# A change to a kernel

A Trainium2 kernel in raw Bass. Each change is traced through the code before it is run; then its result is given, and at the end why.

## The inputs

From the reference program:

~~~python
D_MODEL = 1024
BATCH = 1
SEQ = 256
DEPTH = 2
D_MIX = D_MODEL
HEAD_DIM = 64
M_WIDTH = D_MIX // 2
M_HEAD_DIM = 128
M_HEADS = M_WIDTH // M_HEAD_DIM
M_CHUNK = 64
CONV_W = 4
B_WIDTH = D_MIX // 4
B_HEADS = B_WIDTH // HEAD_DIM
MOBA_BLOCK = 256
MOBA_TOPK = 3
N_WIDTH = D_MIX // 4
N_HEADS = N_WIDTH // HEAD_DIM
CMP_LEN = 32
CMP_STRIDE = 16
CMP_HIDDEN = 128
SEL_BLOCK = 64
SEL_TOPK = 16
WINDOW = 512
Q_BLOCK = 64
D_FF = 4 * D_MODEL
ROPE_THETA = 500000.0
ROT_DIM = HEAD_DIM // 4
NORM_EPS = 1e-6
NEG = -1e30
BIG = 1e9
SPLITS = ((M_WIDTH,) * 4 + (M_HEADS, M_HEADS)
          + (B_WIDTH,) * 3
          + (N_WIDTH,) + (HEAD_DIM,) * 6
          + (3 * N_HEADS,))
D_IN = sum(SPLITS)
SPLIT_POINTS = tuple(int(v) for v in np.cumsum(SPLITS)[:-1])
GRID_W = 64
CTX_LEN = 256
N_MIXERS = 2
N_HEADS_2 = 8
N_KV_HEADS = 2
HEAD_DIM_2 = D_MODEL // N_HEADS_2
KV_REP = N_HEADS_2 // N_KV_HEADS
QKV_DIM = (N_HEADS_2 + 2 * N_KV_HEADS) * HEAD_DIM_2
Q_BLOCK_2 = 128
N_MOD = 6
def setup_inputs(seed=0):
    out = dict(first_inputs(seed))
    for name, value in second_inputs(seed + 1).items():
        if name != "x":
            out[name + "_2"] = value
    return out
def setup_inputs(seed=0):
    import zlib
    import numpy as np
    out = dict(_drawn_inputs(seed))
    spreads = {}
    factors = {'m_norm': 5.06,
     'moba_qk_norm': 8.0,
     'nsa_q_norm': 8.0,
     'nsa_k_norm': 8.0,
     'cmp_pe': 8.0,
     'norm_mix': 3.067,
     'ctx_2': 4.45,
     'norm1_gain_2': 8.0,
     'norm2_gain_2': 8.0,
     'q_norm_gain_2': 8.0,
     'k_norm_gain_2': 8.0,
     'attn_sinks_2': 8.0}
    for name, (base, spread) in spreads.items():
        noise = np.random.default_rng([zlib.crc32(name.encode()), seed]).standard_normal(out[name].shape)
        drawn = base * np.exp(spread * noise) if base else spread * noise
        out[name] = __import__('jax').numpy.asarray(drawn.astype(out[name].dtype))
    for name, factor in factors.items():
        out[name] = (out[name] * factor).astype(out[name].dtype)
    return out
~~~

## The kernel

This version passes the check below. Parts that the changes do not touch are left out, as marked.

~~~python
from contextlib import ExitStack
import numpy as np
import concourse.bass as bass
from concourse import mybir
P = 128
F32 = mybir.dt.float32
U32 = mybir.dt.uint32
ALU = mybir.AluOpType
ACT = mybir.ActivationFunctionType
AX = mybir.AxisListType.X
D = 1024
KT = D // P
S = 256
NT = S // P
DEPTH = 2
# ... lines 16 to 18 left out
MW, MH, MD = 512, 4, 128
HD = 64
NG = 22
# ... lines 22 to 27 left out
CMP_H = 128
H2, KV2, HD2 = 8, 2, 128
# ... lines 30 to 35 stand in the diff
    parts = {}
    i = np.arange(P)
# ... lines 38 to 49 left out
    half = HD2 // 2
# ... lines 51 to 59 left out
    sel = np.zeros((P, 4, P))
    for h in range(4):
        sel[h, h] = 1.0
# ... lines 63 to 65 left out
    at = 0
# ... lines 67 to 71 left out
class Lane:
    def __init__(self, sem):
        self.sem, self.n, self.steps, self.seen = sem, 0, [], {}
    def waits(self, after):
        need = {}
        todo = list(after)
        while todo:
            a = todo.pop()
            if a is None:
                continue
            if isinstance(a, list):
                todo += a
                continue
            sem, v = a
            key = id(sem)
            if self.seen.get(key, 0) < v and (key not in need or need[key][1] < v):
                need[key] = (sem, v)
        for key, (_, v) in need.items():
            self.seen[key] = v
        return list(need.values())
    def do(self, fn, *after):
        self.n += 1
        self.steps.append((fn, self.waits(after), self.sem, 1))
        return (self.sem, self.n)
    def dma(self, count, out, in_, *after, scattered=False):
        count.n += 16
        self.steps.append((lambda e: e.dma_start(out, in_, allow_slow_non_contiguous=scattered), self.waits(after), count.sem, 16))
        return (count.sem, count.n)
    def play(self, e):
        for fn, waits, sem, by in self.steps:
# ... lines 102 to 107 stand in the diff
class Turns:
    def __init__(self, bufs):
        self.bufs, self.free, self.i = bufs, [[] for _ in bufs], 0
    def take(self):
        i = self.i % len(self.bufs)
        self.i += 1
        free, self.free[i] = self.free[i], None
        assert free is not None, "a buffer is taken before its last reader is known"
        return i, self.bufs[i], free
    def done(self, i, *counts):
        self.free[i] = list(counts)
# ... lines 119 to 125 stand in the diff
    def sem(self):
        self.used += 1
        return self.sems[self.used - 1]
    def count(self):
        return Count(self.sem())
    def play_pool(self, e):
        self.pool.play(e)
        if self.soft:
            for c in self.soft:
                e.wait_ge(c.sem, c.n)
            e.dma_reset()
    def run(self):
        with self.nc.Block() as block:
            block.sync(lambda e: self.sp.play(e))
            block.scalar(lambda e: self.act.play(e))
            block.vector(lambda e: self.dve.play(e))
            block.gpsimd(self.play_pool)
            block.tensor(lambda e: self.pe.play(e))
        self.nc.all_engine_barrier(sems_to_clear=range(self.sems[0].num, self.sems[self.used - 1].num + 1))
class Stream:
    def __init__(self, st, ring, plan):
        self.st, self.ring, self.plan = st, ring, plan
        self.counts = [st.count() for _ in ring]
        self.short = st.count()
        if any(len(p) > 2 for p in plan):
            st.soft.append(self.short)
        self.loaded, self.asked, self.at = [], 0, 0
        for _ in ring:
            self.load()
# ... lines 155 to 166 left out
    def take(self):
        self.at += 1
        return self.loaded[self.at - 1]
    def done(self, *counts):
        self.load(*counts)
def mm_group(pairs):
    def fn(e):
        last = None
        for out, terms in pairs:
# ... lines 176 to 181 stand in the diff
        last = None
# ... lines 183 to 188 stand in the diff
        return lambda e: e.tensor_scalar(out, a, s1, None, op0)
    return lambda e: e.tensor_scalar(out, a, s1, s2, op0, op1)
def tt(out, a, b, op):
    return lambda e: e.tensor_tensor(out, a, b, op)
def stt(out, a, s, b, op0, op1):
    return lambda e: e.scalar_tensor_tensor(out=out, in0=a, scalar=s, in1=b, op0=op0, op1=op1)
# ... lines 195 to 198 left out
def cp(out, a):
    return lambda e: e.tensor_copy(out, a)
def af(out, a, func, bias=None, scale=1.0, acc=None):
    def fn(e):
        kw = {} if acc is None else {"accum_out": acc}
        if bias is not None:
            kw["bias"] = bias
        return e.activation(out, a, func, scale=scale, **kw)
    return fn
def flat(ap, pattern, **kw):
    return ap.rearrange(pattern, **kw)
def wide(ap, shape, *axes):
    for a in axes:
# ... lines 212 to 221 stand in the diff
def sigmoid_of(st, out, a, *after):
    t = st.dve.do(ts(out, a, -EXP_MAX, None, ALU.max), *after)
# ... lines 224 to 226 left out
def first_block(st, sb, A, C, x, ring, l):
    pe, dve, act, pool, sp = st.pe, st.dve, st.act, st.pool, st.sp
    at = lambda name: A[name][bass.DynSlice(l, 1)]
    ident = C("ident")
    chunk = lambda w, c0, n: (lambda slot: slot[:, 0:KT * n].rearrange("p (k n) -> p k n", k=KT),
                              w.rearrange("o (k p) n -> p (o k) n", p=P)[:, :, c0:c0 + n])
    w_in, w_out, w1, w2 = at("w_in"), at("w_out"), at("w_ff1"), at("w_ff2")
    nat_w = [(NAT0 - 8, 476), (NAT0 - 8 + 476, 476), (NAT0 - 8 + 952, NAT + 8 - 952)]
    plan = [chunk(w_in, 0, 512), chunk(w_in, 512, 512), chunk(w_in, 1024, 512), chunk(w_in, 1536, 512)]
# ... lines 236 to 243 left out
    hT = sb["hT"]
# ... lines 245 to 250 left out
    QN = arena[:, 0:3072].rearrange("p (t s d) -> p t s d", t=NT, d=HD)
    QT = arena[:, 3072:6144].rearrange("p (s n) -> p s n", n=S)
# ... lines 253 to 263 left out
    par = st.count()
# ... lines 265 to 278 left out
    cols = sb["cols"]
    i, ps, free = st.ps.take()
# ... lines 281 to 289 left out
        ss, rs = sm(NT), sm(NT)
        a = [act.do(af(hn[:, t, :], x[:, t, :], ACT.Square, acc=ss[:, t:t + 1]), *after) for t in range(NT)]
        r = rms_scale(st, rs, ss, D, NT, C("m05")[:, 0:NT], a)
        ready = []
# ... lines 294 to 305 left out
        w, landed = ws.take()
        last = []
        for half in range(2):
# ... lines 309 to 324 left out
    def natural(out, w, landed, c0, n, off=0):
        i, ps, free = st.ps.take()
# ... lines 327 to 329 left out
    w, landed = ws.take()
    i, ps, t = natural(None, w, landed, 0, MW)
# ... lines 332 to 335 left out
    w, landed = ws.take()
    i, ps, t = natural(None, w, landed, 0, MW)
# ... lines 338 to 343 left out
    w, landed = ws.take()
    gi, gps, free = st.ps.take()
    gates = pe.do(mm_group([(gps[0:MH, 0, g * S:(g + 1) * S], [(w[:, k, g * MH:(g + 1) * MH], hT[:, k, :]) for k in range(KT)])
                            for g in range(2)]), landed, ready_h, free)
    i, ps, t = natural(None, w, landed, 8, 468)
# ... lines 349 to 353 left out
        w, landed = ws.take()
        n = nat_w[c + 1][1]
        i, ps, t = natural(None, w, landed, 0, n)
# ... lines 357 to 373 left out
    i, ps, free = st.ps.take()
# ... lines 375 to 381 left out
    bi, bps, free = st.ps.take()
    sel = C("sel").rearrange("p (h m) -> p h m", h=4)
# ... lines 384 to 406 left out
        i, ps, free = st.ps.take()
# ... lines 408 to 422 left out
    scr = sq[:, 0:NT * MW].rearrange("p (t n) -> p t n", t=NT)
# ... lines 424 to 433 left out
    rs = sm(NT * NG)
# ... lines 435 to 461 left out
    have_QT = []
    for q in range(6):
        i, ps, free = st.ps.take()
# ... lines 465 to 471 left out
        for half in range(2):
# ... lines 473 to 477 left out
    w, landed = ws.take()
    i, ps, free = st.ps.take()
# ... lines 480 to 488 left out
    i, ps, free = st.ps.take()
# ... lines 490 to 501 left out
    i, ps, free = st.ps.take()
# ... lines 503 to 507 left out
    i, ps, free = st.ps.take()
# ... lines 509 to 527 left out
    i, ps, free = st.ps.take()
# ... lines 529 to 532 left out
    i, ps, free = st.ps.take()
# ... lines 534 to 542 left out
    bufs = Turns([attn[:, 0:3072], attn[:, 3072:6144]])
    bufs.free = [[roped, mixed[0], hidden], [roped, mixed[0], hidden]]
# ... lines 545 to 585 left out
    ready = []
    for t in range(NT):
        i, ps, free = st.ps.take()
# ... lines 589 to 596 left out
        w, landed = ws.take()
        i, ps, t = natural(None, w, landed, 0, 512)
        ws.done(t)
        xv = x[:, :, c * 512:(c + 1) * 512]
        added = dve.do(tt(xv, xv, ps[:, :, :], ALU.add), t, ready)
# ... lines 602 to 606 left out
        w, landed = ws.take()
        i, ps, free = st.ps.take()
# ... lines 609 to 618 left out
    acc = (p0, p1)
    for c in range(8):
        w, landed = ws.take()
        def fn(e, c=c, w=w):
            for f in range(4):
                for t in range(NT):
                    for half in range(2):
# ... lines 626 to 631 stand in the diff
        xv = x[:, tl, :].rearrange("p (b n) -> p b n", b=2)
        fin = dve.do(tt(xv, xv, acc[tl][:, :, :], ALU.add), t)
    return fin
def in_turn(steps, width):
    waiting, running = list(steps), []
    while waiting or running:
        while waiting and len(running) < width:
            running.append(waiting.pop(0))
        for g in list(running):
            try:
# ... lines 642 to 657 stand in the diff
        used[0] += n
        return small[:, used[0] - n:used[0]]
    par = st.count()
    crow, gains, qkg, sub, sink = sb["crow"], sb["gains"], sb["qkg"], sb["sub"], sb["sink"]
# ... lines 662 to 668 left out
    have = act.dma(par, sub[:, 0:2, :], A["peer_sub_keys_2"][layer].rearrange("a k d -> k a d"))
    bias = Turns([(b, st.count()) for b in (sb["brow"][:, j, :] for j in range(3))])
    ws = Stream(st, sb["ring"], plan)
    i, ps, free = st.ps.take()
# ... lines 673 to 676 left out
    have_sub = dve.do(cp(sub[:, 2:4, :].rearrange("p a n -> p (a n)"), ps[:, 0, P:3 * P]), t)
    st.ps.done(i, have_sub)
    sg = sm(16)
    t = sigmoid_of(st, sg, cT, e)
# ... lines 681 to 687 stand in the diff
            b = act.dma(count, brow, A["ada_b_2"][layer:layer + 1, (first + c) * 512:(first + c + 1) * 512].to_broadcast([2, 512]), bfree, *after)
            i, ps, free = st.ps.take()
            t = pe.do(mm_group([(ps[0:2, 0, :], [(c_of[:, :, k], w[:, k, :]) for k in range(KT)])]), landed, have_c, free)
            ws.done(t)
            mi, mrow, mfree = mrows.take()
            e = dve.do(tt(mrow, ps[0:2, 0, :], brow, ALU.add), t, b, mfree, *after)
# ... lines 694 to 708 stand in the diff
        ss, rs = sm(4), sm(4)
        a = [act.do(af(H[:, g, :], xs[g], ACT.Square, acc=ss[:, g:g + 1]), *after) for g in tiles]
        n = len(tiles)
        r = rms_scale(st, rs[:, 0:n], ss[:, 0:n], D, n, C("m05")[:, 0:n], a)
        ready = []
        for g in tiles:
            t = dve.do(stt(H[:, g, :], xs[g], rs[:, g:g + 1], mod[:, g // 2, 1, :], ALU.mult, ALU.mult), r, made)
            t = dve.do(tt(H[:, g, :], H[:, g, :], mod[:, g // 2, 0, :], ALU.add), t)
            ready.append(transpose_H(g, t))
        return ready
    def transpose_H(g, *after):
        i, ps, free = st.ps.take()
# ... lines 721 to 724 left out
    def project(w, landed, tiles, after):
        i, ps, free = st.ps.take()
        t = pe.do(mm_group([(ps[:, j, :], [(hT[:, k, g * P:(g + 1) * P], w[:, k, :]) for k in range(KT)])
# ... lines 728 to 740 stand in the diff
            st.ps.done(i, e)
            have_Y.append(e)
# ... lines 743 to 749 stand in the diff
            y = Y[:, g, h0 * HD2:(h0 + nh) * HD2]
            scr = QT[:, :].rearrange("p h n -> p (h n)")[:, 0:nh * HD2]
            t = dve.do(tt(scr, y, y, ALU.mult), have_Y, normed)
            t = dve.do(red(r[:, j * nh:(j + 1) * nh], scr.rearrange("p (h d) -> p h d", d=HD2), ALU.add), t)
            normed = [t]
        t = rms_scale(st, r, r, HD2, len(tiles) * nh, C("m05")[:, 0:len(tiles) * nh], t)
        if h0 == 0:
            t = dve.do(ts(r, r, HD2 ** -0.5, None, ALU.mult), t)
        for j, g in enumerate(tiles):
            y = Y[:, g, h0 * HD2:(h0 + nh) * HD2].rearrange("p (h d) -> p h d", d=HD2)
            a = dve.do(tt(y, y, wide(r[:, j * nh:(j + 1) * nh], [P, nh, HD2], 2), ALU.mult), t)
            a = dve.do(tt(y, y, qkg[:, gain:gain + 1, :].to_broadcast([P, nh, HD2]), ALU.mult), a, have)
# ... lines 762 to 768 stand in the diff
            tab = lambda name: wide(C(name)[:, g * 64 + a * 32:g * 64 + a * 32 + 32], [P, 10, 32], 1)
# ... lines 770 to 773 left out
            v = dve.do(tt(ta[3], y2, tab("cos2"), ALU.mult))
# ... lines 775 to 790 stand in the diff
    stat = sm(12)
    done = {g: [] for g in q_tiles}
# ... lines 793 to 796 left out
        mx, den, ex = (stat[:, 4 * j + a:4 * j + a + 1] for a in range(3))
        i, ps, free = st.ps.take()
        a = pe.do(mm_group([(ps[:, 0, 0:nk], [(QT[:, h, g * P:(g + 1) * P], QT[:, H2 + h // 4, lo:4 * P])])]), have_QT, free)
        src = ps[:, 0, 0:nk]
# ... lines 801 to 817 left out
        i, ps, free = st.ps.take()
# ... lines 819 to 822 left out
        i, ps, free = st.ps.take()
# ... lines 824 to 831 left out
    ready = [transpose_H(g, done[g]) for g in q_tiles]
    prod = Turns([bufs[:, 0:1024].rearrange("p (t n) -> p t n", t=2), bufs[:, 1024:2048].rearrange("p (t n) -> p t n", t=2)])
    all_done = [x_ for g in q_tiles for x_ in done[g]]
    prod.free = [all_done, all_done]
    res = []
    for c in range(2):
        w, landed = ws.take()
        for g in q_tiles[::2]:
# ... lines 840 to 847 left out
            prod.done(bi, e)
# ... lines 849 to 858 stand in the diff
        w, landed = ws.take()
# ... lines 860 to 903 stand in the diff
ALL = 1 << 20
class LoopLane(Lane):
    def waits(self, after):
        flatten, todo = [], list(after)
        while todo:
            a = todo.pop(0)
            if isinstance(a, list):
                todo = a + todo
            elif a is not None:
                flatten.append(a)
        best = {}
        for a in flatten:
            key = (id(a[0]), len(a) == 3)
            if self.seen.get(key, 0) < a[1] and (key not in best or best[key][1] < a[1]):
                best[key] = a
        now = {key[0] for key in [*self.seen, *best] if not key[1]}
        best = {key: a for key, a in best.items() if not (key[1] and key[0] in now)}
        for key, a in best.items():
            self.seen[key] = a[1]
        return list(best.values())
    def play_turn(self, e, f, per_turn, go):
        for fn, waits, sem, by in self.steps:
# ... lines 926 to 929 left out
            for w, v in zip(waits, values):
                e.wait_ge(w[0], v)
            fn(e).then_inc(sem, by)
def weights(st, rt, g, *after):
    dve, act = st.dve, st.act
    dots, w, z1, z2 = rt["dots"], rt["w"], rt["z1"], rt["z2"]
    t = dve.do(tt(z1, dots, dots, ALU.mult), *after)
    t = dve.do(ts(z1, z1, GELU_C * 0.044715, GELU_C, ALU.mult, ALU.add), t)
    t = dve.do(tt(z1, z1, dots, ALU.mult), t)
    t = dve.do(ts(z1, z1, -EXP_MAX, None, ALU.max), t)
    t = act.do(af(z2, z1, ACT.Exp, scale=-1.0), t)
    t = dve.do(ts(z2, z2, 1.0, None, ALU.add), t)
    t = dve.do(lambda e: e.reciprocal(z2, z2), t)
    t = dve.do(tt(w, dots, z2, ALU.mult), t)
    return dve.do(tt(w, w, g, ALU.mult), t)
def gather_row(ring_slot, tab, idx, k, layer):
    return lambda e: e.indirect_dma_start(out=ring_slot, out_offset=None, in_=tab,
                                          in_offset=bass.IndirectOffsetOnAxis(ap=idx[:, k:k + 1], axis=0),
# ... lines 948 to 953 stand in the diff
    made = routing(st, rt, C, SC[:, 0, :], None, rt["idx"][:, 0, :], rt["g"][:, 0, :])
    for k in range(TOPK):
# ... lines 956 to 958 left out
        st.pool.steps.append((gather_row(ring[:, k, :], u_tab, rt["idx"][:, 0, :], k, layer), st.pool.waits([made]), c.sem, 16))
    last = (st.dve.sem, st.dve.n)
    st.dve.do(lambda e: e.memset(sb["psum"][:, 0:2, :], 0.0))
    routing(st, rt, C, SC[:, 1, :], last, rt["idx"][:, 1, :], rt["g"][:, 1, :])
    for k in range(TOPK):
        st.dve.do(dot_with(ring[:, k, :], lambda: sb["H"][:, 0, :], rt["dots"][:, k:k + 1]), (st.soft[k].sem, 16))
def experts(nc, st, sb, A, C, layer, tiles):
    rt, ring, H, PO, SC = sb["rt"], sb["gring"], sb["H"], sb["PO"], sb["SC"]
    u_tab, v_tab = (A[n].rearrange("l e d -> (l e) d") for n in ("peer_u_2", "peer_v_2"))
    st.dve, st.act, st.pe, st.pool = (LoopLane(x.sem) for x in (st.dve, st.act, st.pe, st.pool))
    dve, act, pe, pool = st.dve, st.act, st.pe, st.pool
    go = st.sem()
    NS = TOPK // 2
    u_slot, v_slot = [ring[:, j, :] for j in range(NS)], [ring[:, NS + j, :] for j in range(NS)]
    u_in, v_in = [st.count() for _ in range(NS)], [st.count() for _ in range(NS)]
    acc = sb["psum"][:, 0:2, :]
# ... lines 975 to 977 left out
    def add(k):
        def fn(e):
            for half in range(2):
                last = e.matmul(acc[:, half, :], rt["diag"][:, k, :], v_slot[k % NS][:, half * 512:(half + 1) * 512],
                                start=(k == 0), stop=(k == TOPK - 1))
            return last
        return fn
    size = {}
    for part in range(2):
# ... lines 987 to 989 left out
            before = lambda lane, n: (lane.sem, ALL, "before") if n is None else (lane.sem, size[id(lane)] + n, "before")
# ... lines 991 to 993 left out
        idx, g, v_idx = rt["idx"][:, part, :], rt["g"][:, part, :], rt["v_idx"][:, part, :]
        next_idx = rt["idx"][:, 1 - part, :]
        kept = dve.do(cp(v_idx, idx), before(dve, None))
# ... lines 997 to 1002 left out
        made = routing(st, rt, C, rt["scores"], staged, idx, g)
# ... lines 1004 to 1007 left out
            dve.do(dot_with(u_slot[k % NS], (lambda q: lambda: at_tile(H, q))(tile), rt["dots"][:, k:k + 1]),
                   have_w, (u_in[k % NS].sem, 32 * part + 16 * (k // NS) + 16))
# ... lines 1010 to 1023 left out
    def play(lane):
        def fn(e):
# ... lines 1026 to 1035 left out
            if lane is dve:
                total = per_turn[id(pe.sem)][0] * (tiles * PH // 2 + 1)
                e.wait_ge(pe.sem, total)
                e.wait_ge(dve.sem, per_turn[id(dve.sem)][0] * (tiles * PH // 2 + 1))
                e.tensor_tensor(as_acc(PO[:, tiles - 1, :]), as_acc(PO[:, tiles - 1, :]), acc, ALU.add).then_inc(dve.sem, 1)
            if lane is pool:
                for s in u_in + v_in:
                    e.wait_ge(s.sem, s.n * tiles * (PH // 2))
                e.dma_reset()
        return fn
    with nc.Block() as block:
        block.scalar(play(act))
        block.vector(play(dve))
# ... lines 1049 to 1054 stand in the diff
        sems = [ctx.enter_context(nc.semaphore(f"count{i}")) for i in range(44)]
        psum = ctx.enter_context(nc.psum_tensor("psum", [P, 8, 512], F32))
        consts = mem("consts", [P, CONSTS.shape[1]])
        C = lambda name: consts[:, CONST_COLS[name][0]:CONST_COLS[name][0] + CONST_COLS[name][1]]
        x = mem("x", [P, NT, D])
        st = Stage(nc, sems, psum)
        c = st.count()
        st.sp.dma(c, consts[:, :], A["consts"])
# ... lines 1063 to 1068 stand in the diff
            for name, shape in (("hn", [P, NT, D]), ("hT", [P, KT, S]), ("arena", [P, 8192]), ("N", [P, NT, NAT]), ("sq", [P, NT * NG * HD]),
                                ("attn", [P, 6144]), ("small", [P, 640]), ("pe_rows", [32, P]), ("g6", [P, 6, HD]),
# ... lines 1071 to 1079 stand in the diff
            c = st.count()
            t = st.sp.dma(c, out.rearrange("o (t p) d -> p (o t) d", p=P), x[:, :, :])
            st.sp.do(lambda e: e.nop(), t)
# ... lines 1083 to 1137 stand in the diff
                    break
            st = Stage(nc, sems, psum)
# ... lines 1140 to 1154 left out
    A = {name: nc.dram_tensor(f"in_{name}", a.shape, F32, kind="ExternalInput").ap() for name, a in arrays.items()}
# ... lines 1156 to 1159 left out
~~~

## The check

Each version is built for the chip and then run in the instruction-level simulator with its race detector on. The run must end, and the outputs must be finite and agree with the reference within bounds. A version can fail by a data race, a semaphore race, a deadlock, NaN or inf, wrong values, a read of memory that it has not written, or a refusal by the build. The simulator fills memory that was never written with NaN and refuses most reads of bytes that still belong to an earlier tile.

## Change 1, to the kernel above

~~~diff
--- before.py
+++ after.py
@@ -30,6 +30,7 @@
 N_MOD = 6
 PH, TOPK, NK = 8, 16, 128
 NE = NK * NK
+COLUMN_US, STEP_US = 4 / 2400, 0.7
 GELU_C = 2.0 * float(np.sqrt(2.0 / np.pi))
 CONST_COLS = {}
 def constant_table():
@@ -102,6 +103,20 @@
             for s, v in waits:
                 e.wait_ge(s, v)
             fn(e).then_inc(sem, by)
+class PacedLane(Lane):
+    def __init__(self, sem):
+        super().__init__(sem)
+        self.beside, self.rate, self.due = None, 0.0, 0.0
+    def do(self, fn, *after):
+        done = super().do(fn, *after)
+        self.due += self.rate * (fn.us + STEP_US)
+        while self.beside is not None and self.due >= 1.0:
+            self.due -= 1.0
+            try:
+                next(self.beside)
+            except StopIteration:
+                self.beside = None
+        return done
 class Count:
     def __init__(self, sem):
         self.sem, self.n = sem, 0
@@ -119,7 +134,7 @@
 class Stage:
     def __init__(self, nc, sems, psum):
         self.nc, self.sems, self.used = nc, sems, 0
-        self.pe, self.dve, self.act = Lane(self.sem()), Lane(self.sem()), Lane(self.sem())
+        self.pe, self.dve, self.act = PacedLane(self.sem()), Lane(self.sem()), Lane(self.sem())
         self.pool, self.sp = Lane(self.sem()), Lane(self.sem())
         self.soft = []
         self.ps = Turns([psum[:, 2 * i:2 * i + 2, :] for i in range(4)])
@@ -176,6 +191,7 @@
             for i, (a, b) in enumerate(terms):
                 last = e.matmul(out, a, b, start=(i == 0), stop=(i == len(terms) - 1))
         return last
+    fn.us = sum(len(terms) * int(np.prod(terms[0][1].shape[1:])) for _, terms in pairs) * COLUMN_US
     return fn
 def turned(items, ident):
     def fn(e):
@@ -183,6 +199,7 @@
         for out, a in items:
             last = e.transpose(out, a, ident[0:a.shape[0], 0:a.shape[0]])
         return last
+    fn.us = len(items) * P * COLUMN_US
     return fn
 def ts(out, a, s1, s2, op0, op1=None):
     if op1 is None:
@@ -212,10 +229,10 @@
         ap = ap.unsqueeze(a)
     return ap.to_broadcast(shape)
 class Memory:
-    def __init__(self, nc, ctx):
-        self.nc, self.ctx = nc, ctx
+    def __init__(self, nc, ctx, prefix=""):
+        self.nc, self.ctx, self.prefix = nc, ctx, prefix
     def __call__(self, name, shape, dt=F32):
-        return self.ctx.enter_context(self.nc.sbuf_tensor(f"sb_{name}", shape, dt))
+        return self.ctx.enter_context(self.nc.sbuf_tensor(f"sb_{self.prefix}{name}", shape, dt))
 def rms_scale(st, out, ss, width, n, m05, *after):
     a = st.dve.do(ts(out, ss, 1.0 / width, EPS, ALU.mult, ALU.add), *after)
     return st.pool.do(tt(out, out, m05, ALU.pow), a)
@@ -626,6 +643,7 @@
                         last = e.matmul(acc[t][:, half, :], uT[:, 4 * c + f, t * P:(t + 1) * P], w[:, f, half * 512:(half + 1) * 512],
                                         start=(c == 0 and f == 0), stop=(c == 7 and f == 3))
             return last
+        fn.us = 4 * NT * D * COLUMN_US
         t = pe.do(fn, squared[c], landed, f0, f1)
         ws.done(t)
     for tl in range(NT):
@@ -642,16 +660,18 @@
                 next(g)
             except StopIteration:
                 running.remove(g)
-def attention_block(st, sb, A, C, xs, layer):
+def attention_block(st, sb, A, C, xs, kept, layer, part):
     pe, dve, act, pool, sp = st.pe, st.dve, st.act, st.pool, st.sp
-    last = layer == DEPTH - 1
+    context, latents, last = part == "context", part == "latents", part == "last"
     ident, sel = C("ident"), C("sel").rearrange("p (h m) -> p h m", h=4)
     chunk = lambda w, c: (lambda slot: slot[:, :].rearrange("p (k n) -> p k n", k=KT),
                           w.rearrange("(k p) n -> p k n", p=P)[:, :, c * 512:(c + 1) * 512])
     ada, wqkv, wo, wq = A["ada_w_2"][layer], A["w_qkv_2"][layer], A["w_o_2"][layer], A["peer_w_q_2"][layer]
-    plan = [chunk(ada, c) for c in range(6)] + [chunk(wqkv, c) for c in range(3)] + [chunk(wo, c) for c in range(2)]
-    plan += [chunk(ada, c) for c in range(6, 12)] + [chunk(wq, c) for c in range(4)]
-    q_tiles = [0, 1] if last else [0, 1, 2, 3]
+    ada_chunks = [chunk(ada, c) for c in range(12)] if not latents else []
+    plan = ada_chunks[:6] + [chunk(wqkv, c) for c in range(3)] + [chunk(wo, c) for c in range(2)]
+    plan += ada_chunks[6:] + [chunk(wq, c) for c in range(4)]
+    q_tiles = [2, 3] if context else [0, 1]
+    h_tiles = [0, 1, 2, 3] if last else q_tiles
     mod, H, hT, Y, QT, bufs, small = sb["mod"], sb["H"], sb["hT2"], sb["Y"], sb["QT2"], sb["bufs"], sb["small2"]
     used = [0]
     def sm(n):
@@ -681,7 +701,16 @@
     have_c = dve.do(tt(cT, cT, sg, ALU.mult), t)
     c_of = cT.rearrange("p (v k) -> p v k", v=2)
     mrows = Turns([sb["mrow"][:, j, :] for j in range(2)])
-    def modulation(first, norm_gain, *after):
+    spill = st.count()
+    spilled = None
+    def modulation(first, norm_gain, kinds, *after):
+        nonlocal spilled
+        if latents:
+            for j in range(3):
+                t = act.dma(par, mod[:, 0, j, :], kept["mod"][0:1, first // 2 + j, :].to_broadcast([P, D]), *after)
+            made.append(dve.do(stt(mod[:, 0, 1, :], mod[:, 0, 1, :], 1.0, gains[:, norm_gain, :], ALU.add, ALU.mult), t, have))
+            made.append(t)
+            return
         for c in range(6):
             w, landed = ws.take()
             bi, (brow, count), bfree = bias.take()
@@ -694,15 +723,17 @@
             st.ps.done(i, e)
             bias.done(bi, e)
             i, ps, free = st.ps.take()
-            t = pe.do(mm_group([(ps[:, v, :], [(sel[0:2, v, :], mrow)]) for v in range(2)]), e, free)
-            mrows.done(mi, t)
+            t = pe.do(mm_group([(ps[:, v, :], [(sel[0:2, v, :], mrow)]) for v in kinds]), e, free)
+            if context:
+                spilled = act.dma(spill, kept["mod"][:, (first + c) // 2, (c % 2) * 512:(c % 2 + 1) * 512], mrow, e)
+            mrows.done(mi, t, spilled)
             dst = mod[:, :, c // 2, (c % 2) * 512:(c % 2 + 1) * 512]
             if c // 2 == 1:
-                for v in range(2):
+                for v in kinds:
                     e = dve.do(stt(dst[:, v, :], ps[:, v, :], 1.0, gains[:, norm_gain, (c % 2) * 512:(c % 2 + 1) * 512], ALU.add, ALU.mult), t, have, *after)
                 made.append(e)
             else:
-                e = act.do(af(dst, ps[:, :, :], ACT.Copy), t, *after)
+                e = act.do(af(dst[:, kinds[0]:kinds[-1] + 1, :], ps[:, kinds[0]:kinds[-1] + 1, :], ACT.Copy), t, *after)
                 made.append(e)
             st.ps.done(i, e)
     def norm_modulate(tiles, *after):
@@ -728,13 +759,24 @@
                             for j, g in enumerate(tiles)]), landed, after, free)
         return i, ps, t
     made = []
-    modulation(0, 0)
-    ready = norm_modulate([0, 1, 2, 3])
+    joined = None
+    if latents:
+        back = st.count()
+        for src, dst in ((kept["xc"], sb["xc"][:, :, :]), (kept["PO"], H[:, 2:4, :])):
+            act.dma(back, dst, src.rearrange("t p n -> p t n"))
+        t = act.dma(back, mod[:, 1, 2, :], kept["mod"][1:2, 5, :].to_broadcast([P, D]))
+        act.dma(back, QT[:, H2:H2 + KV2, 2 * P:4 * P], kept["kT"].rearrange("p (h n) -> p h n", h=KV2))
+        have_kv = act.dma(back, Y[:, 2:4, (H2 + KV2) * HD2:(H2 + 2 * KV2) * HD2], kept["v"].rearrange("p (t n) -> p t n", t=2))
+        for j in range(2):
+            t = dve.do(tt(H[:, 2 + j, :], H[:, 2 + j, :], mod[:, 1, 2, :], ALU.mult), t, have_kv)
+            joined = dve.do(tt(xs[2 + j], xs[2 + j], H[:, 2 + j, :], ALU.add), t)
+    modulation(0, 0, [1] if context else [0, 1])
+    ready = norm_modulate(h_tiles)
     have_Y = []
     for c in range(3):
         w, landed = ws.take()
         for g in (0, 2):
-            if g not in q_tiles and c < 2:
+            if g not in (q_tiles if c < 2 else h_tiles):
                 continue
             i, ps, t = project(w, landed, (g, g + 1), ready)
             e = act.do(af(Y[:, g:g + 2, c * 512:(c + 1) * 512], ps[:, :, :], ACT.Copy), t)
@@ -743,7 +785,7 @@
         ws.done(t)
     rs = sm(40)
     nq = len(q_tiles)
-    parts = [(0, H2, q_tiles, 0, rs[:, 0:8 * nq]), (H2, KV2, [0, 1, 2, 3], 1, rs[:, 32:40])]
+    parts = [(0, H2, q_tiles, 0, rs[:, 0:8 * nq]), (H2, KV2, h_tiles, 1, rs[:, 32:32 + 2 * len(h_tiles)])]
     normed = []
     for h0, nh, tiles, gain, r in parts:
         for j, g in enumerate(tiles):
@@ -762,7 +804,7 @@
             normed.append(a)
     tmp = bufs[:, 0:2560].rearrange("p (j h a d) -> p j h a d", j=4, h=10, a=2)
     u = None
-    for g in (0, 1):
+    for g in (0, 1) if not context else ():
         y = Y[:, g, 0:10 * HD2].rearrange("p (h a b d) -> p h a b d", h=10, a=2, b=2)
         for a in range(2):
             y1, y2 = y[:, :, a, 0, :], y[:, :, a, 1, :]
@@ -775,16 +817,19 @@
             dve.do(tt(y1, ta[0], ta[1], ALU.subtract), v)
             w_ = dve.do(tt(y2, ta[2], ta[3], ALU.add))
         u = w_
-    have_QT = []
+    have_QT = [have_kv] if latents else []
     for hp in range(5):
-        tiles = q_tiles if hp < 4 else [0, 1, 2, 3]
-        n = len(tiles) * P
+        tiles = q_tiles if hp < 4 else h_tiles
+        cols = slice(tiles[0] * P, (tiles[-1] + 1) * P)
         i, ps, free = st.ps.take()
         t = pe.do(turned([(ps[:, j, g * P:(g + 1) * P], Y[:, g, (2 * hp + j) * HD2:(2 * hp + j + 1) * HD2]) for j in range(2) for g in tiles], ident),
                   u, normed, free)
-        t = act.do(af(QT[:, 2 * hp:2 * hp + 2, 0:n], ps[:, :, 0:n], ACT.Copy), t, normed)
+        t = act.do(af(QT[:, 2 * hp:2 * hp + 2, cols], ps[:, :, cols], ACT.Copy), t, normed)
         st.ps.done(i, t)
         have_QT.append(t)
+    if context:
+        act.dma(spill, kept["kT"].rearrange("p (h n) -> p h n", h=KV2), QT[:, H2:H2 + KV2, 2 * P:4 * P], t)
+        spilled = act.dma(spill, kept["v"].rearrange("p (t n) -> p t n", t=2), Y[:, 2:4, (H2 + KV2) * HD2:(H2 + 2 * KV2) * HD2], have_Y)
     pbufs = Turns([(bufs[:, 1536 * j:1536 * j + 512], bufs[:, 1536 * j + 512:1536 * j + 1024], bufs[:, 1536 * j + 1024:1536 * j + 1536], j) for j in range(2)]
                   + [(sb["bufs3"][:, 0:512], sb["bufs3"][:, 512:1024], sb["bufs3"][:, 1024:1536], 2)])
     pbufs.free = [[u], [u], []]
@@ -849,10 +894,10 @@
             res.append(e)
         ws.done(t)
     made = []
-    modulation(6, 1, res)
+    modulation(6, 1, [1] if context else [0], res, joined)
     ready = norm_modulate(q_tiles, res)
     SC = sb["SC"]
-    n = len(q_tiles) * P
+    n, first = len(q_tiles) * P, q_tiles[0]
     qb = Turns([sb["bufs3"][:, 0:512], sb["bufs3"][:, 512:1024], sb["bufs3"][:, 1024:1536]])
     qb.free = [all_done] * 3
     for c in range(4):
@@ -860,44 +905,65 @@
         for b in range(4):
             blk = 4 * c + b
             i, ps, free = st.ps.take()
-            t = pe.do(mm_group([(ps[:, 0, 0:n], [(w[:, k, b * P:(b + 1) * P], hT[:, k, 0:n]) for k in range(KT)])]), landed, ready, free)
+            t = pe.do(mm_group([(ps[:, 0, 0:n], [(w[:, k, b * P:(b + 1) * P], hT[:, k, first * P:first * P + n]) for k in range(KT)])]), landed, ready, free)
             bi, buf, bfree = qb.take()
             e = act.do(af(buf[:, 0:n], ps[:, 0, 0:n], ACT.Copy), t, bfree)
-            s_ = pe.do(mm_group([(ps[:, 1, g * P:(g + 1) * P], [(buf[:, g * P:(g + 1) * P], sub[:, 2 + blk % 2, :])]) for g in q_tiles]), e, have_sub)
+            s_ = pe.do(mm_group([(ps[:, 1, j * P:(j + 1) * P], [(buf[:, j * P:(j + 1) * P], sub[:, 2 + blk % 2, :])]) for j in range(len(q_tiles))]), e, have_sub)
             qb.done(bi, s_)
-            f = dve.do(cp(SC[:, 0:len(q_tiles) * PH, :].rearrange("p (g h) n -> p g h n", h=PH)[:, :, blk // 2, (blk % 2) * P:(blk % 2 + 1) * P],
-                          ps[:, 1, 0:n].rearrange("p (g n) -> p g n", n=P)), s_, have_QT, all_done)
+            f = dve.do(cp(SC[:, :, :].rearrange("p (g h) n -> p g h n", h=PH)[:, :, blk // 2, (blk % 2) * P:(blk % 2 + 1) * P],
+                          ps[:, 1, 0:n].rearrange("p (g n) -> p g n", n=P)), s_, have_QT, all_done, spilled if c + b == 0 else None)
             st.ps.done(i, e, f)
         ws.done(t)
-    dve.do(lambda e: e.memset(sb["PO"][:, :, :], 0.0), all_done)
-def routing(queue, rt, C, scores, after, idx, g):
+    if not context:
+        dve.do(lambda e: e.memset(sb["PO"][:, :, :], 0.0), all_done)
+        return
+    for name, src in (("H", H[:, 2:4, :]), ("xc", sb["xc"][:, :, :]), ("SC", SC[:, :, :].rearrange("p (g h) n -> p g (h n)", h=PH))):
+        t = sp.dma(spill, kept[name].rearrange("t p n -> p t n"), src, f, ready, res)
+    sp.do(lambda e: e.nop(), t)
+def routing(*arguments):
+    steps = routing_steps(*arguments)
+    while True:
+        try:
+            next(steps)
+        except StopIteration as end:
+            return end.value
+def routing_steps(queue, rt, C, scores, after, idx, g):
     dve, act = queue.dve, queue.act
     v, ix, cand, cand2, tv, tp, abu, abf, ixf, eq, pick = (rt[n] for n in ("v", "ix", "cand", "cand2", "tv", "tp", "abu", "abf", "ixf", "eq", "pick"))
     def top16(vals, idxs, a, b, t):
         x = dve.do(lambda e: e.max(vals[:, 0:8], a), t)
+        yield
         dve.do(lambda e: e.max_index(idxs[:, 0:8], vals[:, 0:8], a), x)
+        yield
         x = dve.do(lambda e: e.match_replace(b, vals[:, 0:8], a, -3.0e38), x)
+        yield
         x = dve.do(lambda e: e.max(vals[:, 8:16], b), x)
+        yield
         return dve.do(lambda e: e.max_index(idxs[:, 8:16], vals[:, 8:16], b), x)
     t = after
     for half in range(2):
-        t = top16(v[:, half, :], ix[:, half, :], scores[:, half * NK:(half + 1) * NK], cand2[:, 0:NK], t)
+        t = yield from top16(v[:, half, :], ix[:, half, :], scores[:, half * NK:(half + 1) * NK], cand2[:, 0:NK], t)
     copied = t
     sums = cand[:, :].rearrange("p (a b) -> p a b", a=TOPK)
     t = dve.do(tt(sums, wide(v[:, 0, :], [P, TOPK, TOPK], 2), wide(v[:, 1, :], [P, TOPK, TOPK], 1), ALU.add), t)
-    t = top16(tv, tp, cand, cand2, t)
+    yield
+    t = yield from top16(tv, tp, cand, cand2, t)
+    yield
     m = dve.do(ts(rt["nm"], tv[:, 0:1], -1.0, None, ALU.mult), t)
     ex = act.do(af(rt["ex"], tv, ACT.Exp, bias=rt["nm"], acc=rt["z"]), m)
     dve.do(lambda e: e.tensor_scalar(abu[:, 0, :], tp, 4, None, ALU.logical_shift_right), t)
     t = dve.do(lambda e: e.tensor_scalar(abu[:, 1, :], tp, TOPK - 1, None, ALU.bitwise_and), t)
+    yield
     t = dve.do(cp(abf, abu), t)
     t2 = dve.do(cp(ixf, ix), copied)
     iota = C("iota")
     for half in range(2):
         q = dve.do(tt(eq[:, half], wide(abf[:, half, :], [P, TOPK, TOPK], 2), wide(iota, [P, TOPK, TOPK], 1), ALU.is_equal), t)
+        yield
         q = dve.do(tt(eq[:, half], eq[:, half], wide(ixf[:, half, :], [P, TOPK, TOPK], 1), ALU.mult), q, t2)
     t = dve.do(red(pick.rearrange("p a k -> p (a k)"), eq.rearrange("p a k j -> p (a k) j"), ALU.add), q)
     made = dve.do(stt(idx, pick[:, 0, :], float(NK), pick[:, 1, :], ALU.mult, ALU.add), t)
+    yield
     r = dve.do(lambda e: e.reciprocal(rt["z"], rt["z"]), ex)
     dve.do(ts(g, rt["ex"], rt["z"], None, ALU.mult), r)
     return made
@@ -948,6 +1014,64 @@
                                           element_offset=layer * NE * D)
 def dot_with(slot, h, out):
     return lambda e: e.scalar_tensor_tensor(out=slot, in0=slot, scalar=1.0, in1=h(), op0=ALU.mult, op1=ALU.mult, accum_out=out)
+def context_experts(st, ex, A, C, kept, l):
+    dve, act, pool, sp, rt = st.dve, st.act, st.pool, st.sp, ex["rt"]
+    H, PO, SC = ex["H"], ex["PO"], ex["SC"].rearrange("p (h n) -> p h n", h=PH)
+    u_tab, v_tab = (A[n].rearrange("l e d -> (l e) d") for n in ("peer_u_2", "peer_v_2"))
+    slots = Turns([(ring, st.count()) for ring in ex["ring"]])
+    st.soft += [c for _, c in slots.bufs]
+    par = st.count()
+    at = lambda name: kept[name][bass.DynSlice(l, 1)].rearrange("o p n -> (o p) n")
+    act.dma(par, H, at("H"))
+    have = act.dma(par, SC, at("SC"))
+    cleared = dve.do(lambda e: e.memset(PO, 0.0))
+    idx, g = (lambda f: rt["idx"][:, f % 3, :]), (lambda f: rt["g"][:, f % 3, :])
+    routed, weighed = {}, {}
+    waiting = []
+    def gather(tab, f, k, use):
+        i, (buf, count), free = slots.take()
+        count.n += 16
+        pool.steps.append((gather_row(buf, tab, idx(f), k, 0), pool.waits([routed[f], free]), count.sem, 16))
+        landed = (count.sem, count.n)
+        waiting.append(lambda: slots.done(i, use(buf, k, landed)))
+        while len(waiting) > len(slots.bufs) - 3:
+            waiting.pop(0)()
+    def dot(buf, k, landed):
+        return dve.do(dot_with(buf, lambda: H, rt["dots"][:, k:k + 1]), landed, have)
+    def add(f):
+        def fn(buf, k, landed):
+            return dve.do(stt(PO, buf, rt["w"][:, k:k + 1], PO, ALU.mult, ALU.add), landed, weighed[f], cleared)
+        return fn
+    def weigh(f):
+        weighed[f] = weights(st, rt, g(f))
+    for f in range(2):
+        routed[f] = yield from routing_steps(st, rt, C, SC[:, f, :], have, idx(f), g(f))
+    for k in range(TOPK):
+        gather(u_tab, 0, k, dot)
+        yield
+    waiting.append(lambda: weigh(0))
+    for f in range(PH):
+        steps = routing_steps(st, rt, C, SC[:, f + 2, :], have, idx(f + 2), g(f + 2)) if f + 2 < PH else iter(())
+        for k in range(TOPK):
+            if f + 1 < PH:
+                gather(u_tab, f + 1, k, dot)
+                yield
+            gather(v_tab, f, k, add(f))
+            for _ in range(3 if TOPK // 2 <= k < TOPK - 1 else 1 << 10 if k == TOPK - 1 else 0):
+                try:
+                    next(steps)
+                except StopIteration as end:
+                    if end.value is not None:
+                        routed[f + 2] = end.value
+                    break
+            yield
+        if f + 1 < PH:
+            waiting.append(lambda f=f: weigh(f + 1))
+    for use in waiting:
+        use()
+    out = st.count()
+    t = sp.dma(out, at("PO"), PO, (dve.sem, dve.n))
+    sp.do(lambda e: e.nop(), t)
 def first_head(st, sb, A, C, layer):
     rt, ring, SC = sb["rt"], sb["gring"], sb["SC"]
     u_tab = A["peer_u_2"].rearrange("l e d -> (l e) d")
@@ -1049,6 +1173,47 @@
         block.gpsimd(play(pool))
         block.tensor(play(pe))
     nc.all_engine_barrier(sems_to_clear=range(st.sems[0].num, st.sems[st.used - 1].num + 1))
+ROUTE = (("v", 32), ("ix", 32), ("cand", 256), ("cand2", 256), ("tv", 16), ("tp", 16), ("abu", 32), ("abf", 32), ("ixf", 32), ("eq", 512), ("pick", 32),
+         ("nm", 1), ("z", 1), ("ex", 16), ("idx", 48), ("g", 48), ("dots", 16), ("w", 16), ("z1", 16), ("z2", 16))
+ROUTE_COLS = sum(n for _, n in ROUTE)
+GATHERS_PER_US = 0.62
+def routing_buffers(buf):
+    rt, at = {}, 0
+    for name, n in ROUTE:
+        rt[name] = buf[:, at:at + n]
+        at += n
+    for name in ("v", "ix", "abu", "abf", "ixf", "pick", "idx", "g"):
+        rt[name] = rt[name].rearrange("p (a k) -> p a k", k=TOPK)
+    rt["eq"] = rt["eq"].rearrange("p (a k j) -> p a k j", a=2, j=TOPK)
+    for name in ("ix", "tp", "abu", "idx"):
+        rt[name] = rt[name].bitcast(U32)
+    return rt
+def second_block_memory(mem, x, psum):
+    sb = {"psum": psum}
+    for name, shape in (("mod", [P, 2, 3, D]), ("H", [P, 4, D]), ("gring", [P, TOPK, D]), ("scores", [P, 11264]),
+                        ("work", [P, 4608]), ("xc", [P, NT, D]), ("small2", [P, 128]), ("gains", [P, 2, D]),
+                        ("crow", [8, 2, P]), ("qkg", [P, 2, HD2]), ("sub", [P, 4, P]), ("sink", [P, H2])):
+        sb[name] = mem(name, shape)
+    gflat = flat(sb["gring"][:, :, :], "p k n -> p (k n)")
+    sb["ring"] = [gflat[:, 4096 * i:4096 * (i + 1)] for i in range(3)]
+    sb["hT2"] = gflat[:, 12288:16384].rearrange("p (k n) -> p k n", k=KT)
+    big, work = sb["scores"], sb["work"]
+    sb["Y"] = big[:, 0:6144].rearrange("p (g n) -> p g n", g=4)
+    sb["QT2"] = big[:, 6144:11264].rearrange("p (h n) -> p h n", h=10)
+    at = NT * PH * 2 * NK
+    sb["SC"] = big[:, 0:at].rearrange("p (f n) -> p f n", n=2 * NK)
+    routes = big[:, at:at + ROUTE_COLS + 2 * NK + 2 * TOPK]
+    at = 11264 - 2560
+    sb["brow"] = big[0:2, at:at + 1536].rearrange("p (j n) -> p j n", j=3)
+    sb["mrow"] = big[0:2, at + 1536:at + 2560].rearrange("p (j n) -> p j n", j=2)
+    sb["bufs"], sb["bufs3"] = work[:, 0:3072], work[:, 3072:4608]
+    sb["PO"] = work[:, 0:2 * D].rearrange("p (g n) -> p g n", g=NT)
+    rt = routing_buffers(routes)
+    rt["diag"] = flat(sb["gains"][:, :, :], "p a n -> p (a n)").rearrange("p (k n) -> p k n", k=TOPK)
+    rt["scores"] = routes[:, ROUTE_COLS:ROUTE_COLS + 2 * NK]
+    rt["v_idx"] = routes[:, ROUTE_COLS + 2 * NK:].rearrange("p (a k) -> p a k", a=2).bitcast(U32)
+    sb["rt"] = rt
+    return sb, [x[:, 0, :], x[:, 1, :], sb["xc"][:, 0, :], sb["xc"][:, 1, :]]
 def build(nc, A, out, upto=99):
     with ExitStack() as ctx:
         mem = Memory(nc, ctx)
@@ -1063,6 +1228,19 @@
         t = st.sp.dma(c, x[:, :, :], A["x"].rearrange("o (t p) d -> p (o t) d", p=P))
         st.sp.do(lambda e: e.nop(), t)
         st.run()
+        kept = {name: nc.dram_tensor(f"kept_{name}", shape, F32).ap() for name, shape in (
+            ("mod", (2, N_MOD, D)), ("kT", (P, KV2 * S)), ("v", (P, 2 * KV2 * HD2)), ("H", (2, P, D)), ("xc", (2, P, D)),
+            ("SC", (2, P, PH * 2 * NK)), ("PO", (2, P, D)))}
+        with ExitStack() as block_memory:
+            sb, xs = second_block_memory(Memory(nc, block_memory, "c_"), x, psum)
+            st = Stage(nc, sems, psum)
+            c = st.count()
+            t = st.sp.dma(c, sb["xc"][:, :, :], A["ctx_2"].rearrange("o (t p) d -> p (o t) d", p=P))
+            st.sp.do(lambda e: e.nop(), t)
+            st.run()
+            st = Stage(nc, sems, psum)
+            attention_block(st, sb, A, C, xs, kept, 0, "context")
+            st.run()
         with ExitStack() as block_memory:
             m1 = Memory(nc, block_memory)
             sb = {}
@@ -1071,9 +1249,15 @@
                                 ("cw2", [P, 2, HD]), ("cols", [P, KT, 8]), ("kv", [16, 4 * HD])):
                 sb[name] = m1(name, shape)
             ring = [m1(f"ring{i}", [P, 4096]) for i in range(2)]
+            ex = {name: m1(f"ex_{name}", [P, n])[:, :] for name, n in (("H", D), ("PO", D), ("SC", PH * 2 * NK))}
+            ex["ring"] = [m1(f"ex_ring{i}", [P, D])[:, :] for i in range(8)]
+            ex["rt"] = routing_buffers(m1("ex_route", [P, ROUTE_COLS]))
             with nc.Fori(0, DEPTH) as l:
                 st = Stage(nc, sems, psum)
+                st.pe.beside, st.pe.rate = context_experts(st, ex, A, C, kept, l), GATHERS_PER_US
                 first_block(st, sb, A, C, x, ring, l)
+                for _ in st.pe.beside or ():
+                    pass
                 st.run()
         if upto == 1:
             st = Stage(nc, sems, psum)
@@ -1083,55 +1267,20 @@
             st.run()
             return
         with ExitStack() as block_memory:
-            m2 = Memory(nc, block_memory)
-            sb = {"psum": psum}
-            for name, shape in (("mod", [P, 2, 3, D]), ("H", [P, 4, D]), ("gring", [P, TOPK, D]), ("scores", [P, 11264]),
-                                ("work", [P, 4608]), ("xc", [P, NT, D]), ("small2", [P, 128]), ("gains", [P, 2, D]),
-                                ("crow", [8, 2, P]), ("qkg", [P, 2, HD2]), ("sub", [P, 4, P]), ("sink", [P, H2])):
-                sb[name] = m2(name, shape)
-            gflat = flat(sb["gring"][:, :, :], "p k n -> p (k n)")
-            sb["ring"] = [gflat[:, 4096 * i:4096 * (i + 1)] for i in range(3)]
-            sb["hT2"] = gflat[:, 12288:16384].rearrange("p (k n) -> p k n", k=KT)
-            big, work = sb["scores"], sb["work"]
-            sb["Y"] = big[:, 0:6144].rearrange("p (g n) -> p g n", g=4)
-            sb["QT2"] = big[:, 6144:11264].rearrange("p (h n) -> p h n", h=10)
-            at = 4 * PH * 2 * NK
-            sb["SC"] = big[:, 0:at].rearrange("p (f n) -> p f n", n=2 * NK)
-            sb["brow"] = big[0:2, at:at + 1536].rearrange("p (j n) -> p j n", j=3)
-            sb["mrow"] = big[0:2, at + 1536:at + 2560].rearrange("p (j n) -> p j n", j=2)
-            sb["bufs"], sb["bufs3"] = work[:, 0:3072], work[:, 3072:4608]
-            sb["PO"] = work[:, 0:4096].rearrange("p (g n) -> p g n", g=4)
-            rt = {"diag": flat(sb["gains"][:, :, :], "p a n -> p (a n)").rearrange("p (k n) -> p k n", k=TOPK)}
-            for name, n in (("scores", 256), ("v", 32), ("ix", 32), ("cand", 256), ("cand2", 256), ("tv", 16), ("tp", 16), ("abu", 32), ("abf", 32),
-                            ("ixf", 32), ("eq", 512), ("pick", 32), ("nm", 1), ("z", 1), ("ex", 16), ("idx", 32), ("v_idx", 32), ("g", 32), ("dots", 16), ("w", 16), ("z1", 16), ("z2", 16)):
-                rt[name] = big[:, at:at + n]
-                at += n
-            for name in ("v", "ix", "abu", "abf", "ixf", "pick", "idx", "v_idx", "g"):
-                rt[name] = rt[name].rearrange("p (a k) -> p a k", a=2)
-            rt["eq"] = rt["eq"].rearrange("p (a k j) -> p a k j", a=2, j=TOPK)
-            for name in ("ix", "tp", "abu", "idx", "v_idx"):
-                rt[name] = rt[name].bitcast(U32)
-            sb["rt"] = rt
-            xs = [x[:, 0, :], x[:, 1, :], sb["xc"][:, 0, :], sb["xc"][:, 1, :]]
-            st = Stage(nc, sems, psum)
-            c = st.count()
-            t = st.sp.dma(c, sb["xc"][:, :, :], A["ctx_2"].rearrange("o (t p) d -> p (o t) d", p=P))
-            st.sp.do(lambda e: e.nop(), t)
-            st.run()
+            sb, xs = second_block_memory(Memory(nc, block_memory, "l_"), x, psum)
             for layer in range(DEPTH):
-                tiles = 2 if layer == DEPTH - 1 else 4
                 st = Stage(nc, sems, psum)
-                attention_block(st, sb, A, C, xs, layer)
+                attention_block(st, sb, A, C, xs, kept, layer, "last" if layer == DEPTH - 1 else "latents")
                 st.run()
                 if upto == 2 + 2 * layer:
                     break
                 st = Stage(nc, sems, psum)
                 first_head(st, sb, A, C, layer)
                 st.run()
-                experts(nc, Stage(nc, sems, psum), sb, A, C, layer, tiles)
+                experts(nc, Stage(nc, sems, psum), sb, A, C, layer, NT)
                 st = Stage(nc, sems, psum)
-                for g in range(tiles):
-                    t = st.dve.do(tt(sb["PO"][:, g, :], sb["PO"][:, g, :], sb["mod"][:, g // 2, 2, :], ALU.mult))
+                for g in range(NT):
+                    t = st.dve.do(tt(sb["PO"][:, g, :], sb["PO"][:, g, :], sb["mod"][:, 0, 2, :], ALU.mult))
                     t = st.dve.do(tt(xs[g], xs[g], sb["PO"][:, g, :], ALU.add), t)
                 st.run()
                 if upto == 3 + 2 * layer:
~~~

### Trace

1. The hunks, in order.
 - `PacedLane` replaces the `pe` lane. It adds a fake clock from `fn.us` and steps a generator; the queue contents are otherwise unchanged.
 - `fn.us` is set on `mm_group`, `turned` and the FF2 closure. `Memory` takes a name prefix.
 - `attention_block` gains `kept` and `part`. One new semaphore `spill` counts DMAs from `mrow`, QT and Y to DRAM, and later H, xc and SC.
 - In the latents part, `back` counts five loads and `par` counts the modulation loads.
 - Q tiles become [2, 3] or [0, 1], and column slices follow. The PO memset is skipped in context.
 - `routing` becomes a generator plus a driver. `context_experts` is new, with eight slots and no PSUM.
 - `second_block_memory` moves `brow` and `mrow` to `scores` columns 8704 to 11264, SC to 0:4096, and the routing buffers after SC.
 - `build` runs the context attention first, then the loop with the generator beside it, then the latents with two tiles.

2. Pacing. Can `PacedLane.do` re-enter itself? The generator issues on `dve`, `act`, `pool` and `sp`, never on `pe`, so no. Any `pe.do` on a `PacedLane` in the left-out lines needs a function with `us`; the printed ones come from `mm_group`, `turned` or the annotated closure.

3. Space. The loop adds H 1024, PO 1024, SC 2048, eight rows 8192 and ROUTE_COLS. Those are 32+32+256+256+16+16+32+32+32+512+32+1+1+16+48+48+16·4 = 1426, so 13,714 words in all. The second block holds 6144+4096+16384+11264+4608+2048+128+2048+256+256+512+8 = 47,752 words, as before. The width NAT and the constants are left out, so the loop's total cannot be formed.

4. Routing buffers against SC: SC ends at 4096; the routes take 1426+256+32 = 1714 columns, to 5810, inside 11264. Y lies there too, but it is dead by then, since a stage barrier separates attention and experts. That overlap is harmless.

5. `context_experts`, by hand. Slots number 8 and `waiting` is cut to 5 entries, so a reused slot has its reader recorded and the assert in `take` holds. For f = 0, the 16 u gathers precede `weigh(0)`; then u(1,k) and v(0,k) alternate. `dots` is overwritten by dot(1) only after `weigh(0)` on the same DVE list. `idx` uses f % 3: routing for f+2 rewrites the copy of f−1 from k = 8 on, when the popped adds of f−1 have made DVE wait on every gather that read it. Each slot has its own count. No fault shows here.

6. The spill in `modulation`, context part. The lines are `e = dve.do(tt(mrow, ps[0:2, 0, :], brow, ALU.add), t, b, mfree, *after)`, `spilled = act.dma(spill, ..., mrow, e)`, and `mrows.done(mi, t, spilled)`. `mrows` has two buffers.
 - c = 0: mrow 0; the DMA makes spill reach 16. c = 1: mrow 1; the DMA targets 32. Its only wait is e(1), and DVE's e(1) has an empty `mfree`. Nothing makes the second DMA wait for the first.
 - c = 2: DVE takes mrow 0 and waits spill ≥ 16, meaning the first DMA. Nothing holds the second DMA back until after that wait.
 - c = 5: DVE waits spill ≥ 64, with the DMA targeting 80 possibly in flight.

7. Can increments of the second DMA satisfy the wait for the first? The Trainium skill's DMA page says two DMAs in flight on one semaphore let `sem ≥ 16(k+1)` pass before DMA k has landed. It adds that an HWDGE DMA on k engines gets its remaining 16 − k increments at once. With a two-partition source, at most two engines work if the slowest dimension is 2, so 14 + 14 already passes 16 with neither copy complete. Both being on ACT does not help: the same page denies FIFO completion per issuing engine. By that wait alone, DVE could then overwrite mrow 0 while it is still being read. The wait at c = 2 can thus be met by different increments. Elsewhere the printed kernel gives each slot of a rotating buffer its own count (`bias`, `Stream.counts`, `slots`).

8. Memory beside it. mrow occupies `scores` columns 10240 to 11264 on partitions 0 and 1; QT head 8 starts at 6144 + 8·512 = 10240 and head 9 ends at 11264. In context, hp = 4 writes heads 8 and 9, columns 256:512, with `act.do(af(QT[...]), t, normed)`. Are the last two mrow DMAs, spill 80 and 96, awaited by then? The first modulation reaches only spill ≥ 64, and neither `t` nor `normed` carries spill. The write is unordered with the last of those reads, spill 96.

9. The reverse case: the kT spill, spill 112, reads QT heads 8 and 9. The second modulation's first `mrow` write has `mfree` at 80 and `res`, and neither waits for 112. That is another pair with no direct wait. The SC write, by contrast, does wait on the last `spilled`, after all 14 DMAs.

10. Latents. `back` is awaited at its full total through `have_kv`. QT's kT load is not hit by mrow, because `modulation` returns early. The QT scratch uses heads 0 and 1 only. `par` is awaited at its latest value for `mod`. H tiles 2 and 3, mod[:, 1, 2] and xc are all written before use. Nothing fails here.

11. Weighing. Step 8 is a data hazard later in the same stage. Step 6 is met earlier, at the third chunk of the first modulation, and does not depend on addresses. A detector that trusted one queue's DMAs to complete in order would instead report the memory overlap of step 8. The forecast is a semaphore race on `spill`, with a data race on mrow and QT as the second candidate.

Verdict before the run: it fails with a semaphore race (chance of passing: 10 in 100).

### Result

The version failed with a semaphore race.

~~~text
SemaphoreRace: DVE (I-385) waits for semaphore $113 count13 >= 16, which can be met by Activation (I-197) (incremented it to 16) and also by Activation (I-202) (incremented it to 32): on hardware the wait may pass after either.
~~~

## Why change 1 failed

Another version passed the same check. Against the failing version (the hunks that bear on the fault; 2 others are left out):

~~~diff
--- before.py
+++ after.py
@@ -700,9 +700,9 @@
     t = sigmoid_of(st, sg, cT, e)
     have_c = dve.do(tt(cT, cT, sg, ALU.mult), t)
     c_of = cT.rearrange("p (v k) -> p v k", v=2)
-    mrows = Turns([sb["mrow"][:, j, :] for j in range(2)])
+    mrows = Turns([(sb["mrow"][:, j, :], st.count()) for j in range(2)])
     spill = st.count()
-    spilled = None
+    spilled, kv_spilled = None, None
     def modulation(first, norm_gain, kinds, *after):
         nonlocal spilled
         if latents:
@@ -718,14 +718,14 @@
             i, ps, free = st.ps.take()
             t = pe.do(mm_group([(ps[0:2, 0, :], [(c_of[:, :, k], w[:, k, :]) for k in range(KT)])]), landed, have_c, free)
             ws.done(t)
-            mi, mrow, mfree = mrows.take()
+            mi, (mrow, kept_count), mfree = mrows.take()
             e = dve.do(tt(mrow, ps[0:2, 0, :], brow, ALU.add), t, b, mfree, *after)
             st.ps.done(i, e)
             bias.done(bi, e)
             i, ps, free = st.ps.take()
             t = pe.do(mm_group([(ps[:, v, :], [(sel[0:2, v, :], mrow)]) for v in kinds]), e, free)
             if context:
-                spilled = act.dma(spill, kept["mod"][:, (first + c) // 2, (c % 2) * 512:(c % 2 + 1) * 512], mrow, e)
+                spilled = act.dma(kept_count, kept["mod"][:, (first + c) // 2, (c % 2) * 512:(c % 2 + 1) * 512], mrow, e)
             mrows.done(mi, t, spilled)
             dst = mod[:, :, c // 2, (c % 2) * 512:(c % 2 + 1) * 512]
             if c // 2 == 1:
@@ -738,12 +738,12 @@
             st.ps.done(i, e)
     def norm_modulate(tiles, *after):
         ss, rs = sm(4), sm(4)
-        a = [act.do(af(H[:, g, :], xs[g], ACT.Square, acc=ss[:, g:g + 1]), *after) for g in tiles]
+        a = [act.do(af(H[:, g, :], xs[g], ACT.Square, acc=ss[:, j:j + 1]), *after) for j, g in enumerate(tiles)]
         n = len(tiles)
         r = rms_scale(st, rs[:, 0:n], ss[:, 0:n], D, n, C("m05")[:, 0:n], a)
         ready = []
-        for g in tiles:
-            t = dve.do(stt(H[:, g, :], xs[g], rs[:, g:g + 1], mod[:, g // 2, 1, :], ALU.mult, ALU.mult), r, made)
+        for j, g in enumerate(tiles):
+            t = dve.do(stt(H[:, g, :], xs[g], rs[:, j:j + 1], mod[:, g // 2, 1, :], ALU.mult, ALU.mult), r, made)
             t = dve.do(tt(H[:, g, :], H[:, g, :], mod[:, g // 2, 0, :], ALU.add), t)
             ready.append(transpose_H(g, t))
         return ready
@@ -771,6 +771,7 @@
             t = dve.do(tt(H[:, 2 + j, :], H[:, 2 + j, :], mod[:, 1, 2, :], ALU.mult), t, have_kv)
             joined = dve.do(tt(xs[2 + j], xs[2 + j], H[:, 2 + j, :], ALU.add), t)
     modulation(0, 0, [1] if context else [0, 1])
+    rows_spilled = [(count.sem, count.n) for _, count in mrows.bufs if context]
     ready = norm_modulate(h_tiles)
     have_Y = []
     for c in range(3):
@@ -824,12 +825,12 @@
         i, ps, free = st.ps.take()
         t = pe.do(turned([(ps[:, j, g * P:(g + 1) * P], Y[:, g, (2 * hp + j) * HD2:(2 * hp + j + 1) * HD2]) for j in range(2) for g in tiles], ident),
                   u, normed, free)
-        t = act.do(af(QT[:, 2 * hp:2 * hp + 2, cols], ps[:, :, cols], ACT.Copy), t, normed)
+        t = act.do(af(QT[:, 2 * hp:2 * hp + 2, cols], ps[:, :, cols], ACT.Copy), t, normed, rows_spilled)
         st.ps.done(i, t)
         have_QT.append(t)
     if context:
         act.dma(spill, kept["kT"].rearrange("p (h n) -> p h n", h=KV2), QT[:, H2:H2 + KV2, 2 * P:4 * P], t)
-        spilled = act.dma(spill, kept["v"].rearrange("p (t n) -> p t n", t=2), Y[:, 2:4, (H2 + KV2) * HD2:(H2 + 2 * KV2) * HD2], have_Y)
+        kv_spilled = act.dma(spill, kept["v"].rearrange("p (t n) -> p t n", t=2), Y[:, 2:4, (H2 + KV2) * HD2:(H2 + 2 * KV2) * HD2], have_Y)
     pbufs = Turns([(bufs[:, 1536 * j:1536 * j + 512], bufs[:, 1536 * j + 512:1536 * j + 1024], bufs[:, 1536 * j + 1024:1536 * j + 1536], j) for j in range(2)]
                   + [(sb["bufs3"][:, 0:512], sb["bufs3"][:, 512:1024], sb["bufs3"][:, 1024:1536], 2)])
     pbufs.free = [[u], [u], []]
@@ -911,15 +912,16 @@
             s_ = pe.do(mm_group([(ps[:, 1, j * P:(j + 1) * P], [(buf[:, j * P:(j + 1) * P], sub[:, 2 + blk % 2, :])]) for j in range(len(q_tiles))]), e, have_sub)
             qb.done(bi, s_)
             f = dve.do(cp(SC[:, :, :].rearrange("p (g h) n -> p g h n", h=PH)[:, :, blk // 2, (blk % 2) * P:(blk % 2 + 1) * P],
-                          ps[:, 1, 0:n].rearrange("p (g n) -> p g n", n=P)), s_, have_QT, all_done, spilled if c + b == 0 else None)
+                          ps[:, 1, 0:n].rearrange("p (g n) -> p g n", n=P)), s_, have_QT, all_done, kv_spilled)
             st.ps.done(i, e, f)
         ws.done(t)
     if not context:
         dve.do(lambda e: e.memset(sb["PO"][:, :, :], 0.0), all_done)
         return
+    mods_spilled = [(count.sem, count.n) for _, count in mrows.bufs]
     for name, src in (("H", H[:, 2:4, :]), ("xc", sb["xc"][:, :, :]), ("SC", SC[:, :, :].rearrange("p (g h) n -> p g (h n)", h=PH))):
         t = sp.dma(spill, kept[name].rearrange("t p n -> p t n"), src, f, ready, res)
-    sp.do(lambda e: e.nop(), t)
+    sp.do(lambda e: e.nop(), t, mods_spilled)
 def routing(*arguments):
     steps = routing_steps(*arguments)
     while True:
@@ -1040,10 +1042,11 @@
         return dve.do(dot_with(buf, lambda: H, rt["dots"][:, k:k + 1]), landed, have)
     def add(f):
         def fn(buf, k, landed):
-            return dve.do(stt(PO, buf, rt["w"][:, k:k + 1], PO, ALU.mult, ALU.add), landed, weighed[f], cleared)
+            added[0] = dve.do(stt(PO, buf, rt["w"][:, k:k + 1], PO, ALU.mult, ALU.add), landed, weighed[f], added[0])
+            return added[0]
         return fn
     def weigh(f):
-        weighed[f] = weights(st, rt, g(f))
+        weighed[f] = weights(st, rt, g(f), (dve.sem, dve.n))
     for f in range(2):
         routed[f] = yield from routing_steps(st, rt, C, SC[:, f, :], have, idx(f), g(f))
     for k in range(TOPK):
~~~

Counting the printed `st.count()` calls in `attention_block`, after the five lane semaphores, makes `spill` count13: `par` 5, three `bias` counts, three ring counts and `short`, then `spill`. (Unprinted lines could shift this, but the message's number fits.)

`spilled = act.dma(spill, ..., mrow, e)` puts every row store on that one semaphore. At c = 0 the store brings it to 16, and at c = 1 to 32. The second store waits only for its own `e`, whose `mfree` is empty. At c = 2 DVE takes row 0 again and waits for 16 through `mrows.done(mi, t, spilled)`. It is DVE's only printed wait for 16 on `spill`, so it is I-385, with I-197 and I-202 as the two stores. Either store's increments can meet that wait.

The rule is in the message, and the Trainium skill's DMA page gives the reason: intermediate counts do not say which transfer landed, and each in-flight slot needs its own semaphore.

The repair gives each `mrows` slot its `kept_count`. The c = 2 store then follows an `e` that already waited for the slot's 16, so the cure is real. `mods_spilled` keeps the final waits. By that wait alone, DVE could overwrite row 0 while it is still being stored, leaving a wrong `kept["mod"]`.

The trace in hindsight. Steps 6 and 7 decided it, and their 16, 32, 64 and 14 + 14 recount correctly.

Step 5 is false at "No fault shows here": successive adds read and write `PO` with no wait on the previous add, and `weigh` reads `dots` with no wait. The skill's VectorE page calls same-engine read-after-write unsafe; the repair adds both waits.

Step 11 is false at "would instead report the memory overlap of step 8". Earlier, `norm_modulate([2, 3])` writes `ss` columns 2 and 3 while `rms_scale` reads 0 and 1, never written (not run); the repair indexes by `j`.

Step 8's pair is closed by `rows_spilled`. Step 9's has no printed direct wait in the passing version either, and its pass settles nothing for a chip.

To carry over. When a change adds DMAs out of a rotating buffer, check whether the wait that frees one slot uses a semaphore that another slot's in-flight DMA also increments. When a tile list stops starting at 0, check every scratch column indexed by tile number against the range that is later read.
